# A change to a kernel

A Trainium2 kernel in raw Bass. Each change is traced through the code before it is run; then its result is given, and at the end why.

## The inputs

From the reference program:

~~~python
D_MODEL = 1024
BATCH = 1
SEQ = 1024
DEPTH = 2
A_HEADS = 8
A_HEAD_DIM = 64
A_WIDTH = A_HEADS * A_HEAD_DIM
IDX_HEADS = 8
IDX_DIM = 64
TOPK_MAX = 256
Q_BLOCK = 128
REL_BUCKETS = 32
REL_MAX_DIST = 128
B_HEADS = 4
B_KEY_DIM = 64
B_VAL_DIM = 128
B_KEY_WIDTH = B_HEADS * B_KEY_DIM
B_VAL_WIDTH = B_HEADS * B_VAL_DIM
GATE_RANK = 16
GATE_NORMALIZER = 16.0
GLA_CHUNK = 64
LRU_WIDTH = D_MODEL
LRU_BLOCKS = 4
LRU_BLOCK_DIM = LRU_WIDTH // LRU_BLOCKS
CONV_WIDTH = 4
LRU_C = 8.0
EPS = 1e-6
N_EVEN = (DEPTH + 1) // 2
N_ODD = DEPTH // 2
EVEN_SPLIT_SIZES = (
    A_WIDTH, A_WIDTH, A_WIDTH, A_WIDTH,
    IDX_HEADS * IDX_DIM, IDX_DIM, IDX_HEADS,
    B_KEY_WIDTH, B_KEY_WIDTH, B_VAL_WIDTH,
    B_VAL_WIDTH, GATE_RANK,
)
EVEN_IN = sum(EVEN_SPLIT_SIZES)
MIX_WIDTH_EVEN = A_WIDTH + B_VAL_WIDTH
kernel_name = "hybrid_dsa_gla_rglru_sandwich"
_drawn_inputs = setup_inputs
def setup_inputs(seed: int = 0) -> dict:
    key = jax.random.key(seed)
    ks = jax.random.split(key, 20)
    f32 = jnp.float32
    def nrm(k, shape, scale):
        return jax.random.normal(k, shape, f32) * scale
    u = jax.random.uniform(ks[16], (N_ODD, LRU_WIDTH), f32, 0.9, 0.999)
    a0 = u ** (1.0 / LRU_C)
    return {
        'x': nrm(ks[0], (BATCH, SEQ, D_MODEL), 1.0),
        'rel_bias': nrm(ks[1], (REL_BUCKETS, A_HEADS), 0.2),
        'pre_norm': 1.0 + nrm(ks[2], (DEPTH, D_MODEL), 0.05),
        'post_norm': 1.0 + nrm(ks[3], (DEPTH, D_MODEL), 0.05),
        'even_w_in': nrm(ks[4], (N_EVEN, D_MODEL, EVEN_IN), D_MODEL ** -0.5),
        'even_gate_w2': nrm(ks[5], (N_EVEN, GATE_RANK, B_KEY_WIDTH), GATE_RANK ** -0.5),
        'even_gate_b2': nrm(ks[6], (N_EVEN, B_KEY_WIDTH), 0.1),
        'even_w_out': nrm(ks[7], (N_EVEN, MIX_WIDTH_EVEN, D_MODEL), MIX_WIDTH_EVEN ** -0.5),
        'odd_w_in': nrm(ks[8], (N_ODD, D_MODEL, 2 * LRU_WIDTH), D_MODEL ** -0.5),
        'odd_conv_w': nrm(ks[9], (N_ODD, CONV_WIDTH, LRU_WIDTH), CONV_WIDTH ** -0.5),
        'odd_conv_b': nrm(ks[10], (N_ODD, LRU_WIDTH), 0.02),
        'odd_w_a': nrm(ks[11], (N_ODD, LRU_BLOCKS, LRU_BLOCK_DIM, LRU_BLOCK_DIM), LRU_BLOCK_DIM ** -0.5),
        'odd_b_a': nrm(ks[12], (N_ODD, LRU_WIDTH), 0.02),
        'odd_w_x': nrm(ks[13], (N_ODD, LRU_BLOCKS, LRU_BLOCK_DIM, LRU_BLOCK_DIM), LRU_BLOCK_DIM ** -0.5),
        'odd_b_x': nrm(ks[14], (N_ODD, LRU_WIDTH), 0.02),
        'odd_lambda': jnp.log(a0) - jnp.log1p(-a0),
        'odd_w_out': nrm(ks[15], (N_ODD, LRU_WIDTH, D_MODEL), LRU_WIDTH ** -0.5),
    }
def setup_inputs(seed=0):
    import zlib
    import numpy as np
    out = dict(_drawn_inputs(seed))
    spreads = {}
    factors = {'rel_bias': 3.087, 'odd_b_a': 22.387, 'odd_b_x': 8.0}
    for name, (base, spread) in spreads.items():
        noise = np.random.default_rng([zlib.crc32(name.encode()), seed]).standard_normal(out[name].shape)
        drawn = base * np.exp(spread * noise) if base else spread * noise
        out[name] = __import__('jax').numpy.asarray(drawn.astype(out[name].dtype))
    for name, factor in factors.items():
        out[name] = (out[name] * factor).astype(out[name].dtype)
    return out
~~~

## The kernel

This version passes the check below. Parts that the changes do not touch are left out, as marked.

~~~python
from contextlib import ExitStack, contextmanager
import itertools
from itertools import zip_longest
import numpy as np
import concourse.bass as bass
from concourse import mybir
F32 = mybir.dt.float32
F32R = mybir.dt.float32r
BF16 = mybir.dt.bfloat16
I32 = mybir.dt.int32
ALU = mybir.AluOpType
ACT = mybir.ActivationFunctionType
P = 128
T = 1024
D = 1024
NT = T // P
KD = D // P
HALF = 512
A_HEADS, A_DIM = 8, 64
PAIRS = A_HEADS // 2
TOPK = 256
B_HEADS, B_KEY, B_VAL = 4, 64, 128
CHUNK = 64
NCH = T // CHUNK
RANK = 16
BUCKETS, MAX_DIST = 32, 128
NEAR = 2 * P
# ... lines 28 to 30 left out
NEG = -3.0e38
# ... lines 32 to 38 left out
BY_COUNT = len(QBS) - len(SIGNED)
BITS = 31
ULP_STEP = 1.25 * 2.0 ** -24
LOGIT_SCALE = (A_DIM ** -0.5, 1.0)
# ... lines 43 to 46 left out
        self.sem, self.n = sem, 0
# ... lines 48 to 60 left out
def build(nc, x, x_cols, pre_cols, index_w, rel_bias, pre_norm, post_norm, even_w_in, even_gate_w2, gate_b2, even_w_out,
# ... lines 62 to 72 left out
    def sem(name):
        return ctx.enter_context(nc.semaphore(name))
    hH = at("hH", [P, KD, T], F32R, R0)
# ... lines 76 to 82 left out
    xt0 = at("xt0", [P, KD, T], F32, R3)
    rq = at("rq", [P, KD, 5 * P], F32, R1)
# ... lines 85 to 190 left out
    wpost2 = at("wpost2", [P, D], F32, R3 + 1 * KB)
    xt2 = at("xt2", [P, 2, D], F32, R0 + 56 * KB)
    tmp2 = at("tmp2", [P, 2, D], F32, R3 + 21 * KB)
    junk3 = at("junk3", [P, D], BF16, R3 + 29 * KB)
    ident = at("ident", [P, P], F32, R4)
    small = at("small", [P, 200], F32, R4 + 512)
    epst, onet = small[:, 0:1], small[:, 1:2]
    ssq, rms, rstd = small[:, 2:10], small[:, 10:18], small[:, 18:26]
    mx, nmx, lsum, inv = small[:, 176:180], small[:, 180:184], small[:, 30:34], small[:, 172:174]
    b2 = small[:, 34:36]
    wcol = small[:, 184:192]
# ... lines 202 to 209 left out
    ps = ctx.enter_context(nc.psum_tensor("ps", [P, 8, HALF], F32))
# ... lines 211 to 223 left out
    FIRST_OPEN = [(MIX, 0), (MIX, 1)] + [(c, 1) for c in range(4)]
    FIRST = FIRST_OPEN + [(c, 0) for c in range(4)]
# ... lines 226 to 242 left out
    def last_product(c):
        if c < C_AV:
            return nth_product("first", max(FIRST.index((c - C_AV + 4, hf)) for hf in range(2)))
# ... lines 246 to 270 left out
    x_in = [sem(f"x_in{t}") for t in range(NT)]
    raw_in = [sem("raw_in0"), sem("raw_in1")]
    rq_first_in = sem("rq_first_in")
    first_high, first_low, squared = (sem(n) for n in ("first_high", "first_low", "squared"))
# ... lines 275 to 292 left out
        sem(n) for n in ("kn_full", "kn_ready", "att_full", "att_ready", "u_full", "st_ready", "o_full", "o_out", "gla_norm", "gla_scaled"))
# ... lines 294 to 300 left out
    rl_ready, rl_full = sem("rl_ready"), sem("rl_full")
    a_gate_in, a_gate_0_in, a_gated = [sem("a_gate_in0"), sem("a_gate_in1")], sem("a_gate_0_in"), sem("a_gated")
    b_gate_in = [sem(f"b_gate_in{j}") for j in range(KD // 2)]
    g_back_in, two_in, scaled_out = [sem("g_back_in0"), sem("g_back_in1")], sem("two_in"), sem("scaled_out")
# ... lines 305 to 310 stand in the diff
    par_in, lam_1, lam_3 = sem("par_in"), sem("lam_1"), sem("lam_3")
    gw_in, gw_hi, gw_lo = sem("gw_in"), sem("gw_hi"), sem("gw_lo")
    xr_ready, conv_done, xch_done, xcl_done = sem("xr_ready"), sem("conv_done"), sem("xch_done"), sem("xcl_done")
    odd_full, xr_pad, sgg_done, silu_g_done = sem("odd_full"), sem("xr_pad"), sem("sgg_done"), sem("silu_g_done")
    input_gated, recurred = sem("input_gated"), sem("recurred")
    gate_full, gate_sig, tanh_done, ratio_done, mult_done, y_done = (
        sem(n) for n in ("gate_full", "gate_sig", "tanh_done", "ratio_done", "mult_done", "y_done"))
    ys_hi, ys_lo = sem("ys_hi"), sem("ys_lo")
    dve_step, act_step, pool_step = sem("dve_step"), sem("act_step"), sem("pool_step")
# ... lines 320 to 322 left out
    ODD_BANK = [0, 1, 6, 7]
    W2_BANK = [2, 4, 0, 6]
# ... lines 325 to 329 left out
    ATT_BANK, O_BANK = 2, 4
    S_BANK = [2, 4]
    IX_BANK = [2, 4, 6]
    TURN_BANK = [1, 6]
# ... lines 334 to 361 left out
        FILLERS.append(parts[:count])
        for p, f, part in parts[:count]:
            ended[p, f] = a
        parts = parts[count:]
# ... lines 366 to 378 stand in the diff
        def load_raw(c):
            if c >= 2:
                sp.wait_ge(w_lo, c - 1)
            starts = {C_BQK: BQ, C_BV: BV, C_AG: AG, C_BG: BG, C_AV: AV}
# ... lines 383 to 391 left out
                sp.dma_start(raw_row[:, c % 2, :], w[0, k * P:(k + 1) * P, :]).then_inc(raw_in[c % 2], 16)
                return
            else:
                n, m = ODD_SEQ[c - C_ODD]
# ... lines 396 to 404 stand in the diff
                load_raw(1)
            if t >= 4:
                sp.wait_ge(squared, t - 3)
            sp.dma_start(xn[t % 4][:, :], x[0, t * P:(t + 1) * P, :]).then_inc(xn_in[t % 4], 16)
        sp.wait_ge(proj_free, low_count("first", FIRST.index((MIX, 1))))
# ... lines 410 to 419 left out
        for i in range(16):
# ... lines 421 to 425 left out
            sp.dma_start(gate_d[c - C_AG, :, hf * HALF:(hf + 1) * HALF], gst[:, hf, :]).then_inc(gate_out[hf], 16)
# ... lines 427 to 437 left out
        def load_a_gate(p, hf):
# ... lines 439 to 442 left out
            cols = slice(hf * HALF, (hf + 1) * HALF)
            sp.dma_start(a_gate[:, cols], gate_d[p, :, cols]).then_inc(a_gate_in[hf], 16)
# ... lines 445 to 450 left out
        for hf in range(2):
# ... lines 452 to 466 left out
        for hf in range(2):
# ... lines 468 to 482 left out
        for i in range(2):
            sp.dma_start(g_back[i][:, :, :], gla_d[i * HALF:(i + 1) * HALF, :].rearrange("(t p) n -> p t n", p=P)).then_inc(g_back_in[i], 16)
# ... lines 485 to 499 left out
        for t in range(NT + 2):
            if t < NT:
                if t >= 2:
                    sp.wait_ge(x1_out[t % 2], 16 * (t // 2))
                    sp.wait_ge(h1_ready, t - 1)
                sp.dma_start(xt1[:, t % 2, :], x[0, t * P:(t + 1) * P, :]).then_inc(x1_in[t % 2], 16)
            if t >= 1 and t - 1 < NT:
                u = t - 1
                sp.wait_ge(x1_ready, u + 1)
                sp.dma_start(x1_d[u * P:(u + 1) * P, :], xt1[:, u % 2, :]).then_inc(x1_out[u % 2], 16)
        for e in range(2):
            sp.wait_ge(x1_out[e], 16 * NT // 2)
# ... lines 512 to 523 left out
        sp.wait_ge(gw_lo, LRU_BLOCKS)
        sp.dma_start(wpost2[:, :], row(post_norm[1])).then_inc(row_in, 16)
        for k in range(2, KD):
            load_raw(C_WOO + k)
# ... lines 528 to 540 stand in the diff
            pool.wait_ge(w_hi, c + 1)
            if C_WOE <= c < C_ODD:
                k = c - C_WOE
                pool.tensor_tensor(woL[:, k, :], raw_row[:, c % 2, :], woH[:, k, :].bitcast(F32), ALU.subtract).then_inc(w_lo, 1)
# ... lines 545 to 553 left out
        settles, steps = itertools.count(), Tally(settle_step)
        def own(ins):
            steps(ins)
            pool.wait_ge(settle_step, steps.n)
        def settle_signs():
            j, b = divmod(next(settles), len(SIGNED))
            w, col = (SIGNED[b] + 1) * P, slice(BY_COUNT + b, BY_COUNT + b + 1)
            up_f, up_i, tried_b = bit_up_f[:, b, :], bit_up_i[:, b, :], tried[:, b:b + 1]
            pool.wait_ge(signs_summed[b], j + 1)
            if j == 0:
                pool.wait_ge(bits_made, BITS + 1)
                own(pool.tensor_scalar(rej[:, col], cnt[:, col], float(w - 2 * TOPK + 1), None, ALU.is_gt))
                own(pool.tensor_scalar(side[:, b:b + 1], rej[:, col], -2.0, 1.0, ALU.mult, ALU.add))
# ... lines 567 to 572 left out
            if j < BITS:
                pool.wait_ge(bit_settled[b], j + 1)
                own(pool.tensor_tensor(tried_b, cand[:, col], up_i[:, j + 1:j + 2], ALU.add))
# ... lines 576 to 580 left out
        pool.memset(epst, EPS).then_inc(const_done, 1)
# ... lines 582 to 627 left out
        for i in range(KD):
            for hf in range(2):
                pool.wait_ge(proj_copied, copy_count("g", C_AG + i, hf))
                pool.tensor_tensor(gst[:, hf, :], gst[:, hf, :], inv_rms[:, hf * HALF:(hf + 1) * HALF], ALU.mult).then_inc(gate_scaled, 1)
# ... lines 632 to 643 left out
        def near_bias(n, e):
# ... lines 645 to 652 left out
            pool.tensor_tensor(dst, nearm[:, qb, NEAR - w:NEAR], near[:, p % 2 * 2 + e, NEAR - w:NEAR], ALU.add).then_inc(near_ready, 1)
# ... lines 654 to 675 left out
        for t in range(1, NT):
# ... lines 677 to 680 left out
            if t >= 2:
                pool.wait_ge(mix_full, t - 1)
# ... lines 683 to 696 left out
    def _(act):
        def high(c):
# ... lines 699 to 710 left out
            if c >= C_ODD:
                i = c - C_ODD
                if i == 2:
                    act.wait_ge(mix_full, NT)
# ... lines 715 to 721 left out
        steps = Tally(act_step)
        def own(ins):
            steps(ins)
            act.wait_ge(act_step, steps.n)
        def square(t, tile, ss, junk):
            own(act.activation(junk[:, :], tile, ACT.Square, accum_out=ss[:, t:t + 1]))
        def root(t, ss, done):
            act.activation(rms[:, t:t + 1], ss[:, t:t + 1], ACT.Sqrt, bias=epst, scale=1.0 / D).then_inc(done, 1)
        act.dma_start(wcol, pre_cols).then_inc(small_in, 16)
        act.dma_start(reltab[:, :], rel_bias[:, :]).then_inc(w2_in, 16)
        act.dma_start(nbt[:, :], near_buckets[:, :]).then_inc(w2_in, 16)
        act.dma_start(b2, gate_b2).then_inc(w2_in, 16)
# ... lines 734 to 743 stand in the diff
            act.wait_ge(xn_in[t % 4], 16 * (t // 4 + 1))
            act.activation(xn[t % 4][:, :], xn[t % 4][:, :], ACT.Square, accum_out=ssq[:, t:t + 1]).then_inc(squared, 1)
        def high_key(hf):
            cols = slice(hf * HALF, (hf + 1) * HALF)
            act.wait_ge(mixed_scaled, hf + 1)
            act.activation(ikH[0:64, cols], iwblr[0:64, cols], ACT.Copy).then_inc(proj_high, 1)
        def high_first(q):
            c, hf = FIRST[q]
            toks = first_tokens(c, hf)
# ... lines 753 to 762 stand in the diff
        for t in range(NT):
            square_x(t)
        act.wait_ge(squared, NT)
        act.activation(rms, ssq, ACT.Sqrt, bias=epst, scale=1.0 / D).then_inc(rms_ready, 1)
        for hf in range(2):
            act.wait_ge(inv_full, hf + 1)
            act.activation(inv_rms[:, hf * HALF:(hf + 1) * HALF], ps[:, 6 + hf, :], ACT.Copy).then_inc(inv_ready, 1)
        high_key(0)
        high_key(1)
        for q in range(2, len(FIRST)):
            high_first(q)
            if FIRST[q][1] == 0 and FIRST[q][0] < 2:
                high(FIRST[q][0])
# ... lines 776 to 785 left out
        def values_out(name, s, t):
            q = nth_product(name, s, t)
            act.wait_ge(proj_full, q + 1)
            dst, factor = (v, rstd) if name == "av" else (bv, rstd_twice)
            act.activation(dst[:, t, s * NEAR:(s + 1) * NEAR], ps[:, q % 2, 0:NEAR], ACT.Identity, scale=factor[:, t:t + 1]).then_inc(proj_copied, 1)
        sums = itertools.count()
        def sum_signs():
            s = next(sums)
            j, b = divmod(s, len(SIGNED))
            qb, col = SIGNED[b], slice(BY_COUNT + b, BY_COUNT + b + 1)
# ... lines 796 to 803 left out
            act.activation(signs[:, 0:(qb + 1) * P], score_of(qb), ACT.Sign, bias=cand[:, col].bitcast(F32), scale=-1.0,
                           accum_out=cnt[:, col]).then_inc(signs_summed[b], 1)
# ... lines 806 to 829 left out
        for hf in range(2):
            for pr, g_l in ((0, g_a), (1, kdec[:, 1, :])):
                act.wait_ge(proj_full, nth_product("gate", pr, hf) + 1)
                act.activation(g_l[:, hf * HALF:(hf + 1) * HALF], ps[:, GATE_BANK(pr, hf), :], ACT.Identity,
                               bias=b2[:, pr:pr + 1]).then_inc(proj_copied, 1)
        act.wait_ge(proj_copied, copy_count("gate", 1, 1))
        for t in range(NT):
# ... lines 837 to 845 left out
            if t == 4:
                act.activation(g_n0[:, :], g_n0[:, :], ACT.Ln, bias=onet).then_inc(ln_ready, 1)
            if t == 5:
                act.activation(g_n1[:, :], g_n1[:, :], ACT.Ln, bias=onet).then_inc(ln_ready, 1)
            for n in range(SIGNS_VALUE[2 * NT + t]):
                sum_signs()
        def exponents(pr):
# ... lines 853 to 855 left out
            act.activation(g_a[:, :], g_c[:, :], ACT.Exp, scale=1.0 / 16).then_inc(exp_ready, 1)
            act.activation(g_b[:, :], g_c[:, :], ACT.Exp, scale=-1.0 / 16).then_inc(exp_ready, 1)
            act.wait_ge(cum_ready, 2 * pr + 2)
            act.activation(g_d[:, :], g_d[:, :], ACT.Exp, scale=-1.0 / 16).then_inc(exp_ready, 1)
        for n, i in enumerate(BQK_ORDER):
            for hf in range(2):
                q = nth_product("bqk", i, hf)
                act.wait_ge(proj_full, q + 1)
                act.activation(bqk[:, i, hf * HALF:(hf + 1) * HALF], ps[:, q % 2, :], ACT.Copy).then_inc(proj_copied, 1)
# ... lines 865 to 874 left out
        def gla_result(u):
# ... lines 876 to 882 left out
            for h in range(B_HEADS):
                ins = act.activation(gjunk[:, h, :], ps[:, O_BANK + h % 2, h // 2 * B_VAL:(h // 2 + 1) * B_VAL], ACT.Square,
                                     scale=rstd[:, u:u + 1], accum_out=gssq[:, u * B_HEADS + h:u * B_HEADS + h + 1])
# ... lines 886 to 910 left out
        act.activation(grms, gssq, ACT.Sqrt, bias=epst, scale=1.0 / B_VAL).then_inc(gla_root, 1)
        act.activation(small[:, 26:27], epst, ACT.Exp)
        def split_pair(p, f):
# ... lines 914 to 920 left out
            act.activation(qkH[p % 2][:, j, hf * HALF:(hf + 1) * HALF], scaled[:, f % 2, :], ACT.Copy,
                           scale=LOGIT_SCALE[j]).then_inc(proj_high, 1)
        def exponent(n, e):
            i, c, w = buffer_of(n, e), column_of(n, e), (n % NT + 1) * P
            act.wait_ge(max_ready[e], n + 1)
            act.activation(prob[:, i, 0:w], prob[:, i, 0:w], ACT.Exp, bias=nmx[:, c:c + 1],
                           accum_out=lsum[:, c:c + 1]).then_inc(exp_done[e], 1)
# ... lines 928 to 939 left out
        for a in range(NW + 2):
# ... lines 941 to 956 left out
            if a == 30:
# ... lines 958 to 960 left out
                act.activation(lam_e, lam_e, ACT.Exp, scale=-1.0).then_inc(lam_1, 1)
# ... lines 962 to 964 left out
        def split_mix(t):
            if t >= 2:
                act.wait_ge(mix_full, t - 1)
# ... lines 968 to 973 left out
        for t in range(NT + 1):
            if t < NT:
                b = S_BANK[t % 2]
                act.wait_ge(mix_full, t + 1)
# ... lines 978 to 981 left out
                act.wait_ge(x1_ready, t + 1)
# ... lines 983 to 990 left out
        def xr_of(n, j, hf):
# ... lines 992 to 995 left out
            act.activation(xr[:, j, 3 + hf * HALF:3 + (hf + 1) * HALF], ps[:, ODD_BANK[i % 4], :], ACT.Copy).then_inc(xr_ready, 1)
# ... lines 997 to 1006 left out
        def silu_of(n, j):
            if n:
                act.wait_ge(y_done, 2 * (n - 1) + j + 1)
            for hf in range(2):
                i = odd_half(n, 2 + j, hf)
                act.wait_ge(odd_full, i + 1)
                act.activation(silu_g[:, j, hf * HALF:(hf + 1) * HALF], ps[:, ODD_BANK[i % 4], :], ACT.Sigmoid).then_inc(sgg_done, 1)
        def sigmoids(n):
            for j in range(2):
                if n:
                    act.wait_ge(recurred, 2 * (n - 1) + j + 1)
                for g, dst, bias in ((0, t_r, bias_a), (1, t_i, bias_x)):
                    act.wait_ge(gate_full, 4 * n + 2 * j + g + 1)
                    b = S_BANK[g]
                    act.activation(dst[:, j, :].rearrange("p (b w) -> p b w", b=2), ps[:, b:b + 2, :], ACT.Sigmoid,
                                   bias=bias[:, 2 * n + j:2 * n + j + 1]).then_inc(gate_sig, 1)
        def decays(n):
            act.wait_ge(gate_sig, 4 * n + 4)
            for j in range(2):
                J = 2 * n + j
                act.activation(t_a[:, j, :], t_r[:, j, :], ACT.Exp, scale=lam_n[:, J:J + 1])
                act.activation(y[:, J, :], t_r[:, j, :], ACT.Tanh, scale=lam_p[:, J:J + 1]).then_inc(tanh_done, 1)
        def roots(n):
            for j in range(2):
                act.wait_ge(ratio_done, 2 * n + j + 1)
                act.activation(t_r[:, j, :], y[:, 2 * n + j, :], ACT.Sqrt).then_inc(mult_done, 1)
# ... lines 1033 to 1080 left out
        high(C_WOO + 3)
        high(C_WOO + 4)
        split_y(6)
        high(C_WOO + 5)
# ... lines 1085 to 1095 stand in the diff
        def own(ins):
            steps(ins)
            dve.wait_ge(dve_step, steps.n)
        def low_parts(k):
            dve.wait_ge(first_high, x_half(k))
            dve.scalar_tensor_tensor(hL[:, k, :], xt0[:, k, :], wcol[:, k:k + 1], hH[:, k, :].bitcast(F32),
                                     ALU.mult, ALU.subtract).then_inc(first_low, 1)
            dve.wait_ge(first_high, index_half(k))
            dve.tensor_tensor(wL[:, :, k, :], rq[:, k, 0:4 * P].rearrange("p (c n) -> p c n", c=4), wH[:, :, k, :].bitcast(F32),
                              ALU.subtract).then_inc(first_low, 1)
            dve.wait_ge(first_high, mixed_half(k))
            dve.tensor_tensor(mxL[:, k, :], rq[:, k, 4 * P:], mxH[:, k, :].bitcast(F32), ALU.subtract).then_inc(first_low, 1)
        def scale_mixed(hf):
            cols = slice(hf * HALF, (hf + 1) * HALF)
            dve.wait_ge(proj_full, FIRST.index((MIX, hf)) + 1)
            dve.tensor_tensor(iwblr[:, cols], ps[:, FIRST_BANK[hf], :], inv_rms[:, cols], ALU.mult).then_inc(mixed_scaled, 1)
        def low_key(hf):
            cols = slice(hf * HALF, (hf + 1) * HALF)
            dve.wait_ge(proj_high, FIRST.index((MIX, hf)) + 1)
            dve.tensor_tensor(ikL[0:64, cols], iwblr[0:64, cols], ikH[0:64, cols].bitcast(F32), ALU.subtract).then_inc(proj_free, 1)
        def low_first(q):
            c, hf = FIRST[q]
            toks = first_tokens(c, hf)
            n, cols = toks.stop - toks.start, slice(toks.start - TOPK, toks.stop - TOPK)
            dve.wait_ge(proj_high, q + 1)
            dve.tensor_tensor(iqL[:, c, cols], ps[:, FIRST_BANK[q], 0:n], iqH[:, c, cols].bitcast(F32), ALU.subtract).then_inc(proj_free, 1)
# ... lines 1122 to 1126 left out
        own(dve.reciprocal(rstd, rms))
        dve.tensor_tensor(rstd_twice, rstd, rstd, ALU.mult).then_inc(rstd_ready, 1)
# ... lines 1129 to 1133 left out
        for q in range(2, len(FIRST)):
            low_first(q)
        dve.wait_ge(proj_full, nth_product("iw") + 1)
        dve.scalar_tensor_tensor(wq[:, :, :], ps[:, nth_product("iw") % 2, 0:NT * A_HEADS].rearrange("p (t h) -> p t h", h=A_HEADS),
                                 float(np.float32(8 ** -0.5)) * A_DIM ** -0.5, rstd.unsqueeze(2).to_broadcast([P, NT, A_HEADS]),
# ... lines 1139 to 1141 left out
        for qb in QBS:
            w = (qb + 1) * P
            for h in range(A_HEADS):
# ... lines 1145 to 1147 left out
                else:
                    dve.wait_ge(acc_done, n)
                    dve.scalar_tensor_tensor(score_of(qb), relu[:, n % 4, 0:w], wq[:, qb, h:h + 1], score_of(qb),
                                             ALU.mult, ALU.add).then_inc(acc_done, 1)
# ... lines 1152 to 1154 left out
        def count(qb, threshold, op, dst):
            j = COL[qb]
            if j >= 2:
                dve.wait_ge(dve_step, steps.n - 1)
            return steps(dve.tensor_scalar(junk1[:, j % 2, 0:(qb + 1) * P], score_of(qb), threshold, None, op, ALU.add,
                                           accum_out=dst[:, j:j + 1]))
        def settle(i):
            cols = slice(0, BY_COUNT)
            dve.wait_ge(dve_step, steps.n)
            own(dve.tensor_scalar(rej[:, cols], cnt[:, cols], float(TOPK), float(1 << (BITS - 1 - i)), ALU.is_lt, ALU.mult))
            if i < BITS - 1:
                own(dve.scalar_tensor_tensor(cand[:, cols], cand[:, cols], 1 << (BITS - 2 - i), rej[:, cols],
# ... lines 1167 to 1169 left out
        def gates_summed(pr):
# ... lines 1171 to 1173 left out
            dve.tensor_tensor_scan(g_c[:, :], reset[:, :], g_l[:, :], 0.0, ALU.mult, ALU.add).then_inc(cum_ready, 1)
            dve.wait_ge(cum_ready, 2 * pr + 1)
            gc = g_c[:, :].rearrange("p (c n) -> p c n", n=CHUNK)
            last = gc[:, :, CHUNK - 1:CHUNK].to_broadcast([P, NCH, CHUNK])
            dve.tensor_tensor(g_d[:, :].rearrange("p (c n) -> p c n", n=CHUNK), gc, last, ALU.subtract).then_inc(cum_ready, 1)
# ... lines 1179 to 1282 left out
        def low_pair_result(p, f):
            hf, j = divmod(f, 2)
            cols = slice(hf * HALF, (hf + 1) * HALF)
# ... lines 1286 to 1288 left out
        def masked(n, e):
# ... lines 1290 to 1297 left out
            dve.tensor_tensor_reduce(out=prob[:, i, 0:w].rearrange("p (b w) -> p b w", b=banks),
                                     in0=ps[:, b:b + banks, 0:wb],
                                     in1=mask_of(qb).rearrange("p (b w) -> p b w", b=banks),
                                     scale=1.0, scalar=NEG, op0=ALU.add, op1=ALU.max,
                                     accum_out=mx[:, c:c + 1]).then_inc(s_masked[e], 1)
# ... lines 1303 to 1325 left out
        def gate_b(i):
            j, hf = B_PIECES[i]
            cols = slice(hf * HALF, (hf + 1) * HALF)
# ... lines 1329 to 1353 left out
        for a in range(NW + 3):
# ... lines 1355 to 1376 left out
            if a == 0:
                dve.wait_ge(gla_root, 1)
                dve.reciprocal(grstd, grms).then_inc(gla_norm, 1)
# ... lines 1380 to 1384 left out
        def after(t, b, weight, xt, tmp, base, wait_out=None):
            dve.wait_ge(post_rms, base + t + 1)
# ... lines 1387 to 1392 left out
            dve.wait_ge(x1_in[t % 2], 16 * (base // 2 + t // 2 + 1))
            dst = xt if wait_out is None else tmp
            dve.tensor_tensor(dst[:, t % 2, :], xt[:, t % 2, :], tmp[:, t % 2, :], ALU.add).then_inc(x1_ready, 1)
# ... lines 1396 to 1414 left out
        dve.wait_ge(mix_full, NT)
        dve.memset(xr[:, :, 0:3], 0.0).then_inc(xr_pad, 1)
        def convolve(n, j):
# ... lines 1418 to 1422 left out
            own(dve.tensor_scalar(xc[:, j, :], xr[:, j, 0:T], conv_w[:, J:J + 1, 0], conv_b[:, J:J + 1], ALU.mult, ALU.add))
            for i in range(1, 4):
                ins = dve.scalar_tensor_tensor(xc[:, j, :], xr[:, j, i:i + T], conv_w[:, J:J + 1, i], xc[:, j, :], ALU.mult, ALU.add)
# ... lines 1426 to 1435 left out
        def ratio(n, j):
            dve.wait_ge(tanh_done, 2 * n + j + 1)
            own(dve.tensor_tensor(t_r[:, j, :], t_a[:, j, :], t_a[:, j, :], ALU.mult))
            dve.scalar_tensor_tensor(y[:, 2 * n + j, :], t_r[:, j, :], 1.0, y[:, 2 * n + j, :], ALU.add, ALU.mult).then_inc(ratio_done, 1)
        def silu_half(n, j, hf):
            i = odd_half(n, 2 + j, hf)
            cols = slice(hf * HALF, (hf + 1) * HALF)
            dve.wait_ge(sgg_done, evictions(i)[1])
            dve.tensor_tensor(silu_g[:, j, cols], ps[:, ODD_BANK[i % 4], :], silu_g[:, j, cols], ALU.mult).then_inc(silu_g_done, 1)
        def recur(n, j):
# ... lines 1446 to 1448 left out
            dve.tensor_tensor_scan(y[:, 2 * n + j, :], t_a[:, j, :], t_i[:, j, :], 0.0, ALU.mult, ALU.add).then_inc(recurred, 1)
# ... lines 1450 to 1484 left out
        for hf in range(2):
# ... lines 1486 to 1488 left out
        for hf in range(2):
            silu_half(n, 1, hf)
        gated(n, 0)
        recur(n, 1)
        gated(n, 1)
# ... lines 1494 to 1504 stand in the diff
            (lH, lL), (rH, rL) = lhs, rhs
            pe.matmul(dst, lH, rH, start=k == 0, stop=False)
            pe.matmul(dst, lH, rL, start=False, stop=False)
            return pe.matmul(dst, lL, rH, start=False, stop=k == nk - 1)
        def weights_first(bank, weights, hf, xs=(lambda k: hH[:, k, :], lambda k: hL[:, k, :]), ks=range(KD)):
            cols = slice(hf * HALF, (hf + 1) * HALF)
            for k in ks:
                last = three(ps[:, bank, :], [w[:, k, :] for w in weights], [h(k)[:, cols] for h in xs], k, KD)
            return last
        def bank_free(q):
            key = PRODUCTS[q - 2]
            if key[0] == "first":
                key = ("first", len(FIRST) - 1)
# ... lines 1518 to 1528 left out
        def token_tile(name, i, t, ks=range(KD)):
# ... lines 1530 to 1534 left out
            toks = slice(t * P, (t + 1) * P)
            for k in ks:
                last = three(ps[:, q % 2, 0:NEAR], (hH[:, k, toks], hL[:, k, toks]),
                             (wH[:, slot:slot + 2, k, :], wL[:, slot:slot + 2, k, :]), k, KD)
            if ks[-1] == KD - 1:
                last.then_inc(proj_full, 1)
        def index_weights(c, k):
            return (mxH[:, k, :], mxL[:, k, :]) if c == MIX else (wH[:, c, k, :], wL[:, c, k, :])
        def first_out(q):
            toks = first_tokens(*FIRST[q])
# ... lines 1545 to 1548 left out
        def spread_rstd():
            pe.wait_ge(rstd_ready, 1)
            pe.wait_ge(bias_row, 1)
            for t in range(NT):
                last = pe.transpose(ps[:, 6 + t // 4, t % 4 * P:(t % 4 + 1) * P], rstd[:, t:t + 1].to_broadcast([P, P]), ident[:, :])
                if t % 4 == 3:
                    last.then_inc(inv_full, 1)
        def first_products(q, k, x, w, **flags):
            dst, toks = first_out(q)
            return pe.matmul(dst, index_weights(FIRST[q][0], k)[w], (hH, hL)[x][:, k, toks], **flags)
# ... lines 1559 to 1577 stand in the diff
        pe.wait_ge(inv_ready, 2)
        for q in range(len(FIRST_OPEN), len(FIRST)):
            dst, toks = first_out(q)
            if q >= len(FIRST_OPEN) + 2:
                pe.wait_ge(proj_free, low_count("first", q - 2))
            for k in range(KD):
                last = three(dst, index_weights(FIRST[q][0], k), (hH[:, k, toks], hL[:, k, toks]), k, KD)
            last.then_inc(proj_full, 1)
        pe.wait_ge(mixed_scaled, 2)
        pe.wait_ge(proj_free, low_count("first", 1))
        for t in range(NT):
            last = pe.matmul(ps[:, nth_product("iw") % 2, t * A_HEADS:(t + 1) * A_HEADS], iwblr[64:64 + A_HEADS, t * P:(t + 1) * P],
                             ident[64:64 + A_HEADS, 64:64 + A_HEADS], start=True, stop=True)
        last.then_inc(proj_full, 1)
        pe.wait_ge(ik_twice, 32)
        def head_product(e, b, w, q, k):
            rows = slice(64 * e, 64 * e + 64)
            (qh, ql), (kh, kl) = [t[rows] for t in q], [t[rows] for t in k]
            banks, wb = pieces(w)
            for i in range(banks):
                cols = slice(i * wb, (i + 1) * wb)
                yield pe.matmul(ps[:, b + i, 0:wb], qh, kh[:, cols], start=True, stop=False)
                yield pe.matmul(ps[:, b + i, 0:wb], qh, kl[:, cols], start=False, stop=False)
                yield pe.matmul(ps[:, b + i, 0:wb], ql, kh[:, cols], start=False, stop=True)
        def side_by_side(products):
            last = [None, None]
            for pair in zip_longest(*products):
                for e, ins in enumerate(pair):
                    if ins is not None:
                        last[e] = ins
            return last
        def head_scores(qb, c):
            toks = slice(qb * P - TOPK, (qb + 1) * P - TOPK)
            n = QBS.index(qb) * A_HEADS + 2 * c
            if qb == QBS[0]:
                pe.wait_ge(proj_free, low_count("first", FIRST.index((c, 0))))
# ... lines 1614 to 1628 left out
        for hf in range(2):
            for pr in range(2):
                rows = slice(64 + 32 * pr, 96 + 32 * pr)
                pe.matmul(ps[:, GATE_BANK(pr, hf), :], w2[rows, pr, :], iwblr[rows, hf * HALF:(hf + 1) * HALF],
# ... lines 1633 to 1638 left out
        def gla_turn(t):
            toks = slice(t * P, (t + 1) * P)
# ... lines 1641 to 1649 left out
            for pr in range(2):
                last = pe.transpose(ps[:, O_BANK, NEAR + pr * P:NEAR + (pr + 1) * P], bqk[:, 2 + pr, toks], ident[:, :])
            last.then_inc(kn_full, 1)
# ... lines 1653 to 1670 left out
        def gla_output(u):
# ... lines 1672 to 1676 left out
            for pr in range(2):
                cols = slice(pr * B_VAL, (pr + 1) * B_VAL)
# ... lines 1679 to 1684 left out
                for e in range(2):
                    h = 2 * pr + e
                    last = pe.matmul(ps[:, O_BANK + e, cols], att[:, u % 2, h, :], bv[:, u, h * B_VAL:(h + 1) * B_VAL],
                                     start=False, stop=True)
            last.then_inc(o_full, 1)
# ... lines 1690 to 1696 left out
        def pair_part(p, f, part):
# ... lines 1698 to 1706 left out
            last = weights_first(PAIR_BANK(p, f), (wH[:, j], wL[:, j]), hf, ks=range(2 * part, 2 * part + 2))
# ... lines 1708 to 1721 left out
        def turn(g):
            n, first, m = BLOCKS[g]
            for e in range(2):
# ... lines 1725 to 1728 left out
                for i in range(m):
                    last = pe.transpose(ps[:, TURN_BANK[e], i * P:(i + 1) * P],
                                        prob[:, buffer_of(n, e), (first + i) * P:(first + i + 1) * P], ident[:, :])
                last.then_inc(turn_full, 1)
# ... lines 1733 to 1747 left out
        def turn_gla(i):
# ... lines 1749 to 1754 left out
            for t in range(NT // 2):
                last = pe.transpose(ps[:, 0, t * P:(t + 1) * P], g_back[hf][:, t, j * P:(j + 1) * P], ident[:, :])
            last.then_inc(b_turned, 1)
# ... lines 1758 to 1785 left out
        def out_tile(t, s, mh, ml, woh, wol, lo_done, freed, full):
# ... lines 1787 to 1792 left out
            for hf in range(2):
                cols = slice(hf * HALF, (hf + 1) * HALF)
                for k in range(KD):
                    last = three(ps[:, S_BANK[s] + hf, :], (mh[:, s, k, :], ml[:, s, k, :]), (woh[:, k, cols], wol[:, k, cols]), k, KD)
            last.then_inc(full, 1)
        def turn_h1(t, s):
# ... lines 1799 to 1801 left out
            for k in range(KD):
                last = pe.transpose(ps[:, 6 + k // 4, k % 4 * P:(k % 4 + 1) * P], hn1[:, s, k * P:(k + 1) * P], ident[:, :])
            last.then_inc(h1_turned, 1)
        even = (msH, msL, woH, woL, ms_lo)
        out_tile(0, 0, *even, None, mix_full)
        out_tile(1, 1, *even, None, mix_full)
        turn_h1(0, 0)
        with rounds(pe, (NT - 2) // 2) as i:
            for s in range(2):
                out_tile(2 * i + s + 2, s, *even, post_done, mix_full)
                turn_h1(2 * i + s + 1, 1 - s)
        def odd_chunk(i, ks=range(KD)):
# ... lines 1814 to 1822 left out
            last = weights_first(ODD_BANK[i % 4], (w_slot_H[c % 3], w_slot_L[c % 3]), hf,
                                 xs=(lambda k: h1H[:, k, :], lambda k: h1L[k // 4][:, k % 4, :]), ks=ks)
            if ks[-1] == KD - 1:
                last.then_inc(odd_full, 1)
        def block_gates(n):
            pe.wait_ge(xcl_done, 2 * n + 2)
            pe.wait_ge(gw_lo, n + 1)
            for j in range(2):
                for g in range(2):
                    if 4 * n + 2 * j >= 2:
                        pe.wait_ge(gate_sig, 4 * n + 2 * j + g - 1)
                    for hf in range(2):
                        cols = slice(hf * HALF, (hf + 1) * HALF)
                        for k in range(2):
                            last = three(ps[:, S_BANK[g] + hf, :],
                                         (gwH[:, g, k, j * P:(j + 1) * P], gwL[:, g, k, j * P:(j + 1) * P]),
                                         (xcH[:, k, cols], xcL[:, k, cols]), k, 2)
                    last.then_inc(gate_full, 1)
# ... lines 1841 to 1847 left out
        for i in range(2, 8):
            odd_chunk(i)
        for n in range(LRU_BLOCKS):
            block_gates(n)
# ... lines 1852 to 1860 stand in the diff
        pe.wait_ge(gate_sig, 4 * LRU_BLOCKS)
        for k in range(KD):
            pe.wait_ge(w_lo, C_WOO + k + 1)
            pe.wait_ge(ys_lo, k + 1)
            for t in range(4):
                if (k, t) == (0, 2):
                    pe.wait_ge(silu_g_done, 4 * LRU_BLOCKS - 2)
                if (k, t) == (1, 3):
                    pe.wait_ge(silu_g_done, 4 * LRU_BLOCKS)
                    final_part(t, 0)
                if (k, t) != (0, 3):
                    last = final_part(t, k)
                if k == KD - 1:
# ... lines 1874 to 1881 stand in the diff
          "odd_w_a", "odd_w_x", "odd_w_out"]
def laid_out(inputs):
    arrays = {name: np.ascontiguousarray(inputs[name]) for name in _WHOLE}
    def columns(a):
# ... lines 1886 to 1889 left out
    arrays["x_cols"] = np.ascontiguousarray(np.asarray(inputs["x"])[0].T)
    arrays["pre_cols"] = np.ascontiguousarray(columns(inputs["pre_norm"][0]))
    w = np.asarray(inputs["even_w_in"])[0].reshape(KD, P, -1).transpose(1, 0, 2)
    index_w = np.zeros((P, KD, 5 * P), w.dtype)
    index_w[:, :, 0:BQ - IQ] = w[:, :, IQ:BQ]
    for at in BLR_AT:
        index_w[:, :, 4 * P + at:4 * P + at + RANK] = w[:, :, BLR:BLR + RANK]
    arrays["index_w"] = index_w
# ... lines 1898 to 1913 left out
def kernel(**inputs):
# ... lines 1915 to 1922 left out
    args["out"] = nc.dram_tensor("out_0", (1, T, D), F32, kind="ExternalOutput").ap()
# ... lines 1924 to 1926 left out
~~~

## The check

Each version is built for the chip and then run in the instruction-level simulator with its race detector on. The run must end, and the outputs must be finite and agree with the reference within bounds. A version can fail by a data race, a semaphore race, a deadlock, NaN or inf, wrong values, a read of memory that it has not written, or a refusal by the build. The simulator fills memory that was never written with NaN and refuses most reads of bytes that still belong to an earlier tile.

## Change 1, to the kernel above

~~~diff
--- before.py
+++ after.py
@@ -305,6 +305,7 @@
     b_turned, b_gated = sem("b_turned"), sem("b_gated")
     ms_first = sem("ms_first")
     row_in = sem("row_in")
+    last_half_full, x_half_in = sem("last_half_full"), sem("x_half_in")
     ms_hi, ms_lo, mix_full, post_rms, post_done, x1_ready = (sem(n) for n in ("ms_hi", "ms_lo", "mix_full", "post_rms", "post_done", "x1_ready"))
     x1_in, x1_out = [sem("x1_in0"), sem("x1_in1")], [sem("x1_out0"), sem("x1_out1")]
     rms1_ready, h1_ready, h1_turned, h1h_done, h1l_done = (sem(n) for n in ("rms1_ready", "h1_ready", "h1_turned", "h1h_done", "h1l_done"))
@@ -366,13 +367,17 @@
     def filler(a):
         return FILLERS[a] if a < len(FILLERS) else []
     def x_half(k):
+        return 3 * k + 2 if k else 4
+    def index_half(k):
+        return 3 * k + 3 if k else 1
+    def mixed_half(k):
+        return 3 * k + 4 if k else 2
+    def all_high(k):
+        return 3 * k + 4
+    def x_low(k):
         return 3 * k + 1
-    def index_half(k):
-        return 3 * k + 2
-    def mixed_half(k):
+    def mixed_low(k):
         return 3 * k + 3
-    def weights_landed(eng, k):
-        eng.wait_ge(x_in[k] if k else rq_first_in, 32 if k else 16)
     block = ctx.enter_context(nc.Block())
     @block.sync
     def _(sp):
@@ -396,9 +401,12 @@
                 at_col = m // 2 * D + (2 * n + m % 2) * P
                 src = w_odd[:, :, at_col:at_col + P]
             sp.dma_start(raw[:, c % 2, :, :], src).then_inc(raw_in[c % 2], 16)
-        for k in range(KD):
+        sp.dma_start(rq[:, 0, :], index_w[:, 0, :]).then_inc(rq_first_in, 16)
+        sp.dma_start(xt0[:, 0, HALF:], x_cols[0:P, HALF:]).then_inc(x_half_in, 16)
+        sp.dma_start(xt0[:, 0, 0:HALF], x_cols[0:P, 0:HALF]).then_inc(x_in[0], 16)
+        for k in range(1, KD):
             sp.dma_start(xt0[:, k, :], x_cols[k * P:(k + 1) * P, :]).then_inc(x_in[k], 16)
-            sp.dma_start(rq[:, k, :], index_w[:, k, :]).then_inc(x_in[k] if k else rq_first_in, 16)
+            sp.dma_start(rq[:, k, :], index_w[:, k, :]).then_inc(x_in[k], 16)
         for t in range(NT):
             if t == 4:
                 load_raw(0)
@@ -528,13 +536,18 @@
         sp.wait_ge(y_done, KD)
         for t in range(2):
             sp.dma_start(xt2[:, t % 2, :], x1_d[t * P:(t + 1) * P, :]).then_inc(x1_in[t % 2], 16)
-        for t in range(NT):
+        for t in range(NT - 1):
             sp.wait_ge(x1_ready, NT + t + 1)
             sp.dma_start(out[0, t * P:(t + 1) * P, :], tmp2[:, t % 2, :]).then_inc(x1_out[t % 2], 16)
             if t + 2 < NT:
                 sp.dma_start(xt2[:, t % 2, :], x1_d[(t + 2) * P:(t + 3) * P, :]).then_inc(x1_in[t % 2], 16)
+        t = NT - 1
+        for hf in range(2):
+            cols = slice(hf * HALF, (hf + 1) * HALF)
+            sp.wait_ge(x1_ready, NT + t + 1 + hf)
+            sp.dma_start(out[0, t * P:(t + 1) * P, cols], tmp2[:, t % 2, cols]).then_inc(x1_out[t % 2], 16)
         for e in range(2):
-            sp.wait_ge(x1_out[e], 16 * NT)
+            sp.wait_ge(x1_out[e], 16 * (NT + e))
     @block.gpsimd
     def _(pool):
         def low(c):
@@ -734,10 +747,16 @@
         act.wait_ge(const_done, 3)
         act.activation(small[:, 26:27], epst, ACT.Sqrt)
         def high_x(k):
-            act.wait_ge(x_in[k], 32 if k else 16)
-            act.activation(hH[:, k, :], xt0[:, k, :], ACT.Identity, scale=wcol[:, k:k + 1]).then_inc(first_high, 1)
+            if k:
+                act.wait_ge(x_in[k], 32)
+                act.activation(hH[:, k, :], xt0[:, k, :], ACT.Identity, scale=wcol[:, k:k + 1]).then_inc(first_high, 1)
+            else:
+                for landed, cols in ((x_half_in, slice(HALF, T)), (x_in[0], slice(0, HALF))):
+                    act.wait_ge(landed, 16)
+                    act.activation(hH[:, 0, cols], xt0[:, 0, cols], ACT.Identity, scale=wcol[:, 0:1]).then_inc(first_high, 1)
         def high_index(k):
-            weights_landed(act, k)
+            if k == 0:
+                act.wait_ge(rq_first_in, 16)
             act.activation(wH[:, :, k, :], rq[:, k, 0:4 * P].rearrange("p (c n) -> p c n", c=4), ACT.Copy).then_inc(first_high, 1)
             act.activation(mxH[:, k, :], rq[:, k, 4 * P:], ACT.Copy).then_inc(first_high, 1)
         def square_x(t):
@@ -753,10 +772,13 @@
             n = toks.stop - toks.start
             act.wait_ge(proj_full, q + 1)
             act.activation(iqH[:, c, toks.start - TOPK:toks.stop - TOPK], ps[:, FIRST_BANK[q], 0:n], ACT.Copy).then_inc(proj_high, 1)
+        high_index(0)
         act.wait_ge(small_in, 16)
+        high_x(0)
         for k in range(KD):
-            high_x(k)
-            high_index(k)
+            if k:
+                high_x(k)
+                high_index(k)
             if k == 3:
                 act.wait_ge(bias_sum, 1)
                 act.activation(brow[:, :], ps[0:A_HEADS, 7, 0:3 * P], ACT.Copy).then_inc(bias_row, 1)
@@ -1085,11 +1107,18 @@
         split_y(7)
         for k in range(6, KD):
             high(C_WOO + k)
-        for t in range(NT):
+        for t in range(NT - 1):
             b = W2_BANK[t % 4]
             act.wait_ge(mix_full, NT + t + 1)
             own(act.activation(junk3[:, :].rearrange("p (b w) -> p b w", b=2), ps[:, b:b + 2, :], ACT.Square, accum_out=ssq[:, t:t + 1]))
             root(t, ssq, post_rms)
+        t, b = NT - 1, W2_BANK[(NT - 1) % 4]
+        act.wait_ge(last_half_full, 1)
+        own(act.activation(junk3[:, 0:HALF], ps[:, b, :], ACT.Square, accum_out=ssq[:, 0:1]))
+        own(act.activation(ssq[:, 1:2], ssq[:, 0:1], ACT.Identity, bias=epst, scale=1.0 / D))
+        act.wait_ge(mix_full, 2 * NT)
+        own(act.activation(junk3[:, HALF:D], ps[:, b + 1, :], ACT.Square, accum_out=ssq[:, t:t + 1]))
+        act.activation(rms[:, t:t + 1], ssq[:, t:t + 1], ACT.Sqrt, bias=ssq[:, 1:2], scale=1.0 / D).then_inc(post_rms, 1)
     @block.vector
     def _(dve):
         steps = Tally(dve_step)
@@ -1494,11 +1523,24 @@
         for k in range(4, KD):
             low_y(k)
         dve.wait_ge(row_in, 48)
-        for t in range(NT):
+        for t in range(NT - 1):
             def stored():
                 if t >= 2:
                     dve.wait_ge(x1_out[t % 2], 16 * (NT // 2 + t // 2))
             after(t, W2_BANK[t % 4], wpost2, xt2, tmp2, NT, stored)
+        t, b = NT - 1, W2_BANK[(NT - 1) % 4]
+        halves = [slice(hf * HALF, (hf + 1) * HALF) for hf in range(2)]
+        dve.wait_ge(x1_out[t % 2], 16 * (NT // 2 + t // 2))
+        dve.wait_ge(last_half_full, 1)
+        dve.tensor_tensor(tmp2[:, t % 2, halves[0]], ps[:, b, :], wpost2[:, halves[0]], ALU.mult)
+        dve.wait_ge(mix_full, 2 * NT)
+        own(dve.tensor_tensor(tmp2[:, t % 2, halves[1]], ps[:, b + 1, :], wpost2[:, halves[1]], ALU.mult))
+        dve.wait_ge(post_rms, 2 * NT)
+        own(dve.reciprocal(rstd[:, t:t + 1], rms[:, t:t + 1]))
+        dve.wait_ge(x1_in[t % 2], 16 * NT)
+        for cols in halves:
+            dve.scalar_tensor_tensor(tmp2[:, t % 2, cols], tmp2[:, t % 2, cols], rstd[:, t:t + 1], xt2[:, t % 2, cols],
+                                     ALU.mult, ALU.add).then_inc(x1_ready, 1)
     @block.tensor
     def _(pe):
         def three(dst, lhs, rhs, k, nk):
@@ -1559,19 +1601,21 @@
         pe.wait_ge(const_done, 3)
         opened = range(len(FIRST_OPEN))
         for k in range(KD - 1):
-            pe.wait_ge(first_high, mixed_half(k))
-            for q in opened:
-                first_products(q, k, 0, 0, start=k == 0, stop=False)
-            pe.wait_ge(first_low, x_half(k))
+            for hf in (1, 0):
+                pe.wait_ge(first_high, all_high(k) - (k == 0 and hf == 1))
+                for q in opened:
+                    if FIRST[q][1] == hf:
+                        first_products(q, k, 0, 0, start=k == 0, stop=False)
+            pe.wait_ge(first_low, x_low(k))
             for q in opened:
                 first_products(q, k, 1, 0, start=False, stop=False)
-            pe.wait_ge(first_low, mixed_half(k))
+            pe.wait_ge(first_low, mixed_low(k))
             for q in opened:
                 first_products(q, k, 0, 1, start=False, stop=False)
             if k == 1:
                 bias_rows()
         spread_rstd()
-        pe.wait_ge(first_low, mixed_half(KD - 1))
+        pe.wait_ge(first_low, mixed_low(KD - 1))
         for q in opened:
             dst, toks = first_out(q)
             three(dst, index_weights(FIRST[q][0], KD - 1), (hH[:, KD - 1, toks], hL[:, KD - 1, toks]), KD - 1, KD).then_inc(proj_full, 1)
@@ -1852,9 +1896,9 @@
             first = odd_half(n, 2, 0)
             for i in range(first, first + (8 if n + 2 < LRU_BLOCKS else 4)):
                 odd_chunk(i)
-        def final_part(t, k):
+        def final_part(t, k, halves=range(2)):
             toks = slice(t * P, (t + 1) * P)
-            for hf in range(2):
+            for hf in halves:
                 cols = slice(hf * HALF, (hf + 1) * HALF)
                 last = three(ps[:, W2_BANK[t % 4] + hf, :], (ysH[k][:, toks], ysL[k][:, toks]), (w2oH[k][:, cols], w2oL[k][:, cols]), k, KD)
             return last
@@ -1874,8 +1918,15 @@
                     last.then_inc(mix_full, 1)
         for t in range(4, NT):
             pe.wait_ge(post_done, NT + t - 3)
-            for k in range(KD):
-                last = final_part(t, k)
+            if t < NT - 1:
+                for k in range(KD):
+                    last = final_part(t, k)
+            else:
+                for hf in range(2):
+                    for k in range(KD):
+                        last = final_part(t, k, range(hf, hf + 1))
+                    if hf == 0:
+                        last.then_inc(last_half_full, 1)
             last.then_inc(mix_full, 1)
     ctx.close()
 _WHOLE = ["x", "rel_bias", "pre_norm", "post_norm", "even_w_in", "even_gate_w2", "even_w_out", "odd_w_in",
~~~

### Trace

1. The diff, in order.
 - New semaphores `last_half_full`, `x_half_in`.
 - `x_half`, `index_half`, `mixed_half` renumber `first_high`; `all_high`, `x_low`, `mixed_low` are new; `weights_landed` goes.
 - sp loads `rq[:,0]` first, then `xt0[:,0]` in two halves.
 - sp stores the last output tile in two halves; the final wait becomes `16 * (NT + e)`.
 - act: `high_x(0)` splits, `high_index(0)` moves ahead, other waits change.
 - act: last tile's square in halves, through `ssq[:,0:1]`, `ssq[:,1:2]`.
 - dve: last tile by halves with a fused scale and add.
 - pe: opening products ordered by half; `final_part` takes halves; tile 7 runs half by half.

2. `first_high` counts on act. Order for k=0: `high_index(0)` gives wH at 1, mxH at 2; `high_x(0)` gives the upper half at 3, the lower at 4. For k=1: hH 5, wH 6, mxH 7. Formulas: `index_half(0)=1`, `mixed_half(0)=2`, `x_half(0)=4`; `x_half(1)=5`, `index_half(1)=6`, `mixed_half(1)=7`; `x_half(7)=23`, `mixed_half(7)=25`. `all_high(0)=4`, `all_high(1)=7`. All agree. ScalarE is strict FIFO by the Trainium skill's PSUM page, so counts rise in issue order.

3. `first_low` on dve: `low_parts(k)` raises x-low, index-low, mixed-low: 3k+1, 3k+2, 3k+3. `x_low(k)=3k+1`, `mixed_low(k)=3k+3` agree. In `low_parts(0)` the first wait is now 4, then 1 and 2, already met. hL reads all of `xt0[:,0]`, both halves landed since act waited on both before raising 3 and 4.

4. Do the loads cover what is read? `rq_first_in` reaches 16 for `rq[:,0,:]`; act waits for it. `x_half_in` 16 covers columns 512 to 1023, `x_in[0]` 16 columns 0 to 511. For k≥1 `x_in[k]` gets two DMAs of 16, and `high_x(k)` waits for 32, the full sum, before `high_index(k)` reads rq on the same engine. Any other user of `x_in[0]` expecting 32 is not printed; the old code also waited 16 there for k=0. `wcol` is read after `small_in` 16; `high_index(0)` uses Copy without wcol. Closed.

5. PE opening at k=0. `FIRST_OPEN` is (MIX,0),(MIX,1),(0..3,1). For hf=1 the wait is `all_high(0) - 1 = 3`: wH, mxH and the upper half done. Which tokens does hf=1 read? `first_tokens` is omitted; iqH columns begin at TOPK, so hf=1 for c is presumably the upper 512 columns, and (MIX,1) likewise. An hf=0 chunk other than (MIX,0) has fewer tokens (256 to 511). The old name order and full sizes fit. For hf=0 the wait is 4. Start flags: each q has its own bank `FIRST_BANK[q]`, so reordering within k=0 leaves each bank's `start` first. Six opened banks, with 6 and 7 apparently used by `inv_full` and bias. Closed on the printed lines.

6. After the last opened k=6, the k=7 wait is only `first_low >= mixed_low(7) = 24`, which implies `first_high >= 25` through dve's own waits. hH[7], wH[7], mxH[7] are therefore complete. Closed.

7. PE tail. `W2_BANK` = 2,4,0,6; tile 7 uses 6 and 7, as tile 3 did. Before it PE waits `post_done >= NT+4 = 12`, tile 3's release. Half 0 runs k=0..7 in bank 6, `last_half_full` 1; half 1 in bank 7, `mix_full` 16. `three(..., k, KD)` starts at k=0 and stops at 7 for each bank. Act and dve both read bank 6 after `last_half_full`. Does that collide? The skill's PSUM page says ScalarE and VectorE reads of one bank × quadrant at once raise a collision. How does the old code order this? `after` starts with `dve.wait_ge(post_rms, base + t + 1)`, so dve read the banks only after act's Square and root.

8. In the new code act issues Square on `ps[:, b, :]` after `last_half_full >= 1`, and dve issues `tensor_tensor(tmp2..., ps[:, b, :], wpost2...)` after the same value and `x1_out[1] >= 16 * 7 = 112`. Nothing else stands between them. Same for bank 7: act waits `mix_full >= 16`, dve the same, both read `ps[:, b + 1, :]`. Is there an ordering edge elsewhere? Act reaches Square of half 0 after its tile 6 root, dve its product after `after(6)`, which waited `post_rms` 15. Neither waits on the other for tile 7 until `post_rms >= 16`. On bank 7, dve finishes the half 0 product, act finishes its two small activations, and both wake on `mix_full` 16. The two reads start together, on all four quadrants.

9. Does the check count read against read? The race is two reads, with no data conflict; the chip page calls it a bank conflict. Does passing code elsewhere do two-engine reads of one bank unordered? `low_first` on dve waits `proj_high` after act; `silu_half` waits `sgg_done` after act; `scale_mixed` alone reads MIX. `masked` is dve only. Each printed pair is ordered act first, dve second, though data dependence causes this as well. The pattern does not settle whether the simulator flags it; the check lists a PSUM bank conflict among data races.

10. The rest of the tail. `ssq[:,0:1]` and `[:,1:2]` are rewritten by act; their earlier readers are act's own roots, ordered through `own` of later steps in FIFO order. Root of tile 0 and 1 completed, as `post_rms` was consumed. Arithmetic: `ssq1 = s0/D + eps`, then sqrt(s1/D + ssq1): correct. `junk3` halves are disjoint and preceded by owned writes.

11. dve: `tmp2[:,1]` guard: stores to slot 1 before the end are tiles 1,3,5. `x1_out[1]`: 4 increments in the first layer gives 64, plus 3 gives 112. The wait is 112, correct. First product is unowned, but the second `own` waits only `dve_step`; the half 0 product has no `then_inc`. The final fused op on half 0 reads it after the second product and reciprocal, both waited. VectorE completion is in order, and the skill says one intervening op removes staleness; but does the detector accept the second op's increment as covering the first? In-order completion covers it. `x1_in[1] >= 128`: 4+4 loads, correct.

12. `x1_ready` ends at 17; sp waits 16 then 17. `x1_out[0]` ends at 128, `x1_out[1]` at 64+48+32 = 144 = 16·9. Both agree, with no hang. Two half stores share a semaphore but only the total is awaited.

13. Forecast: counts, values and slots close everywhere. The one opening is act and dve reading banks 6 and 7 with nothing between them. That is a PSUM bank conflict by the PSUM page, so a data race is the likelier first failure, with doubt only on whether read against read is reported.

Verdict before the run: it fails with a data race (chance of passing: 36 in 100).

### Result

The version failed with a data race.

~~~text
PsumBankConflict: PSUM bank conflict (core 0): Activation READ(ps) and the earlier DVE READ(ps) both use PSUM bank 6, partitions 0-31, and nothing orders them: the earlier instruction is DVE instruction #963 and engine Activation is only synchronized with DVE instructions through #952.
Prior Instruction I-5374 : DVE TensorTensor wait:S[last_half_full]>=1 out=[dt.float32@tmp2_195_set+1024:[[2048, 128], [1, 512]]] in=[dt.float32@ps_set+3072:[[4096, 128], [1, 512]], dt.float32@wpost2_193_set:[[1024, 128], [1, 512]]] op=AluOpType.mult 
Current Instruction I-3236 : ACT Activation wait:S[last_half_full]>=1 out=[dt.bfloat16@junk3_196_set:[[1024, 128], [1, 512]], dt.float32@small_198_set+2:[[200, 128], [1, 1]]] in=[dt.float32@ps_set+3072:[[4096, 128], [1, 512]], 0, 1, 0] func=ActivationFunctionType.Square  update:S[act_step]++1
~~~

## Trying a fix

Step 8 found it: DVE #963, the half 0 product, and ACT I-3236, the half 0 Square, both start on `last_half_full` and read bank 6; ACT's view of DVE ends at #952. Bank 7 has the same opening on `mix_full`. Each product must wait for its Square.

~~~diff
--- before.py
+++ after.py
@@ -1115,8 +1115,10 @@
         t, b = NT - 1, W2_BANK[(NT - 1) % 4]
         act.wait_ge(last_half_full, 1)
-        own(act.activation(junk3[:, 0:HALF], ps[:, b, :], ACT.Square, accum_out=ssq[:, 0:1]))
+        act.activation(junk3[:, 0:HALF], ps[:, b, :], ACT.Square, accum_out=ssq[:, 0:1]).then_inc(post_rms, 1)
+        act.wait_ge(post_rms, 2 * NT)
         own(act.activation(ssq[:, 1:2], ssq[:, 0:1], ACT.Identity, bias=epst, scale=1.0 / D))
         act.wait_ge(mix_full, 2 * NT)
-        own(act.activation(junk3[:, HALF:D], ps[:, b + 1, :], ACT.Square, accum_out=ssq[:, t:t + 1]))
+        act.activation(junk3[:, HALF:D], ps[:, b + 1, :], ACT.Square, accum_out=ssq[:, t:t + 1]).then_inc(post_rms, 1)
+        act.wait_ge(post_rms, 2 * NT + 1)
         act.activation(rms[:, t:t + 1], ssq[:, t:t + 1], ACT.Sqrt, bias=ssq[:, 1:2], scale=1.0 / D).then_inc(post_rms, 1)
     @block.vector
@@ -1532,9 +1534,9 @@
         halves = [slice(hf * HALF, (hf + 1) * HALF) for hf in range(2)]
         dve.wait_ge(x1_out[t % 2], 16 * (NT // 2 + t // 2))
-        dve.wait_ge(last_half_full, 1)
+        dve.wait_ge(post_rms, 2 * NT)
         dve.tensor_tensor(tmp2[:, t % 2, halves[0]], ps[:, b, :], wpost2[:, halves[0]], ALU.mult)
-        dve.wait_ge(mix_full, 2 * NT)
+        dve.wait_ge(post_rms, 2 * NT + 1)
         own(dve.tensor_tensor(tmp2[:, t % 2, halves[1]], ps[:, b + 1, :], wpost2[:, halves[1]], ALU.mult))
-        dve.wait_ge(post_rms, 2 * NT)
+        dve.wait_ge(post_rms, 2 * NT + 2)
         own(dve.reciprocal(rstd[:, t:t + 1], rms[:, t:t + 1]))
         dve.wait_ge(x1_in[t % 2], 16 * NT)
~~~

`post_rms` stands at 15 after tile 6; the two Squares make it 16 and 17, the root 18. DVE reads bank 6 after 16, bank 7 after 17, and takes the root after 18, so every pair of readers is ordered. No wait forms a cycle. ScalarE waits for each count before its next increment. The remaining risk is the half 0 product without an increment of its own, covered only by the later owned step. Chance of passing: 86 in 100.

The patched version passed the check.

The run confirms that both readings are ordered and that the half 0 product may stay without an increment; the patched version was not run on a chip. It cures the fault, giving up only the overlap of Square and product on one bank. A DVE increment that ACT waits for would do too. "ScalarE waits for each count before its next increment" holds for 16 and 17; no such wait stands between 15 and 16. "covered only by the later owned step" leaves out the owned reciprocal. The count of 15 after tile 6 takes eight increments from the first layer, whose lines are left out; the wait `base + t + 1` in `after` agrees with it.

## Why change 1 failed

The deciding rule comes from the message and the PSUM page: two engines on one bank × quadrant conflict, reads against reads included. Before the change, `after` began with `dve.wait_ge(post_rms, base + t + 1)`, which follows ACT's Square through `own` and `root`. A chip would be harmed where the reads overlap: the page measured that pair raising `PSUM_COLLISION`, readers mostly getting wrong data.

The trace in hindsight. The verdict was right. Steps 7 and 8 decided it. The failing result settles step 9's doubt: read against read is reported.

Step 6 holds: `low_parts(7)` waits `mixed_half(7)` = 3·7+4 = 25 before it raises `first_low` to 24, though the call of `low_parts` is left out. Step 9 is false in "the check lists a PSUM bank conflict among data races": the check names a data race and does not mention PSUM banks; only the result shows that the conflict is counted as one. Step 5 rested on the omitted `first_tokens` and banks.

Step 11's doubt over the half 0 product was not settled by the failing run, which stopped earlier. The patched version still gives that product no increment and passes, so the check accepts the later owned steps as covering it. Step 12's totals recount correctly: 17, 128, 144.

To carry over. When a change lets two engines access the same PSUM bank and 32-partition quadrant, look for an order between the accesses, even if both only read. Two waits on the same semaphore value do not order them against each other.
